# A change to a kernel

A Trainium2 kernel in raw Bass. Each change is traced through the code before it is run; then its result is given, and at the end why.

## The inputs

From the reference program:

~~~python
D_MODEL = 1024
BATCH = 1
SEQ = 1024
DEPTH = 1
CTX_LEN = 256
GRID_W = 64
MIX_WIDTH = D_MODEL
HY_WIDTH = MIX_WIDTH // 2
HG_WIDTH = MIX_WIDTH - HY_WIDTH
HG_HEADS = 4
HG_HEAD_DIM = HG_WIDTH // HG_HEADS
HY_ORDER = 2
HY_SHORT = 3
HY_BANDS = 16
HY_POS_DIM = 2 * HY_BANDS + 1
HY_FILTER_HIDDEN = 64
HY_DECAY_TARGET = 1e-2
HY_FAST_DECAY = 0.3
HY_SLOW_DECAY = 1.5
HY_WINDOW_SHIFT = 0.05
CHUNK = 64
N_EXPERTS = 16
CAPACITY_FACTOR = 2
EXPERT_FF = 2 * D_MODEL
IN_COLS = 3 * HY_WIDTH + 5 * HG_WIDTH
EPS = 1e-6
DEPTH_2 = 2
MIX_W = D_MODEL
FOURIER_W = MIX_W // 4
FOURIER_GROUPS = 4
FOURIER_GD = FOURIER_W // FOURIER_GROUPS
POOL_W = MIX_W // 4
POOL_WINDOWS = (2, 4, 8, 16)
POOL_GD = POOL_W // len(POOL_WINDOWS)
ATTN_W = MIX_W - FOURIER_W - POOL_W
QK_DIM = 64
V_DIM = 2 * QK_DIM
N_HEADS = ATTN_W // V_DIM
QK_W = N_HEADS * 2 * QK_DIM
Q_BLOCK = 128
ROPE_THETA = 10000.0
A_OFF = 0
B_OFF = A_OFF + FOURIER_W
Q_OFF = B_OFF + POOL_W
K_OFF = Q_OFF + QK_W
def setup_inputs(seed=0):
    out = dict(first_inputs(seed))
    for name, value in second_inputs(seed + 1).items():
        if name != "x":
            out[name + "_2"] = value
    return out
def setup_inputs(seed=0):
    import zlib
    import numpy as np
    out = dict(_drawn_inputs(seed))
    spreads = {}
    factors = {'ctx': 8.0,
     'c_ctx': 8.0,
     'hy_conv_b': 5.138,
     'hy_pos_b1': 3.801,
     'hy_freq1': 8.0,
     'hy_pos_b2': 3.218,
     'hy_freq2': 8.0,
     'hy_norm_g': 5.101,
     'hg_lb': 5.534,
     'hg_norm_g': 7.145,
     'norm2_g': 4.88,
     'ctx_2': 2.706,
     'norm_g_2': 4.217,
     'qk_norm_g_2': 8.0,
     'lam_vecs_2': 8.0,
     'subln_g_2': 7.177}
    for name, (base, spread) in spreads.items():
        noise = np.random.default_rng([zlib.crc32(name.encode()), seed]).standard_normal(out[name].shape)
        drawn = base * np.exp(spread * noise) if base else spread * noise
        out[name] = jnp.asarray(drawn.astype(out[name].dtype))
    for name, factor in factors.items():
        out[name] = (out[name] * factor).astype(out[name].dtype)
    return out
~~~

## The kernel

This version passes the check below. Parts that the changes do not touch are left out, as marked.

~~~python
import math
from contextlib import ExitStack, contextmanager
import concourse.bass as bass
import numpy as np
from concourse import mybir
F32 = mybir.dt.float32
F32R = mybir.dt.float32r
BF16 = mybir.dt.bfloat16
U32 = mybir.dt.uint32
ALU = mybir.AluOpType
ACT = mybir.ActivationFunctionType
AX = mybir.AxisListType.X
P = 128
D = 1024
KD = D // P
SEQ = 1024
NT = SEQ // P
CTX = 256
NC_ = CTX // P
# ... lines 20 to 23 left out
HY = 512
HG_HEADS = 4
LEVELS = 7
# ... lines 27 to 38 left out
QK = 64
# ... lines 40 to 61 left out
        self.load = [Lane(self.sem(f"load_done_{i}")) for i in range(12)]
# ... lines 63 to 73 left out
        self.core, self.nc, self.name = core, core.nc, name
# ... lines 75 to 79 left out
    def sb(self, name, shape, dt=F32):
        return self.stack.enter_context(self.nc.sbuf_tensor(f"{self.name}_{name}", shape, dt))
# ... lines 82 to 85 left out
        core = self.core
# ... lines 87 to 94 left out
        core = self.core
        mine, core.used_sems = core.used_sems, []
# ... lines 97 to 115 left out
    nc.tensor.matmul(out, lhs[0], rhs[0], start=start, stop=False)
    nc.tensor.matmul(out, lhs[0], rhs[1], start=False, stop=False)
    return nc.tensor.matmul(out, lhs[1], rhs[0], start=False, stop=stop)
# ... lines 119 to 124 left out
AT_A, N_A = offsets(VEC_A)
AT_B, N_B = offsets(VEC_B)
# ... lines 127 to 143 left out
        bias = st.sb("bias", [2, len(groups) * BANK])
        pos, pos_w1, pos_w2 = st.sb("pos", [POS, SEQ]), st.sb("pos_w1", [POS, HFF]), st.sb("pos_w2", [HFF, HFF])
        lin, turns, wave = (st.sb(k, [HFF, SEQ]) for k in ("lin", "turns", "wave"))
        bank = st.banks(8)
# ... lines 148 to 333 left out
        self.core, self.nc = core, core.nc
        self.raw = [st.sb(f"raw{i}", [P, KD, BANK]) for i in range(self.RING)]
        self.rows = [st.sb(f"rows{i}", [2, BANK]) for i in range(self.ROWS)]
        self.bank = st.banks(2)
        self.done, self.copied = (core.sem(f"late_{k}") for k in ("product", "rows_copied"))
        self.lane, self.kept = core.load[9:9 + self.RING], core.hstore[0:self.ROWS]
    def load(self, sp, j):
        if j >= self.RING:
            sp.wait_ge(self.done, j - self.RING + 1)
        sp.dma_start(self.raw[j % self.RING][:, :, :], late_weights(self.core, LATE_EARLY + j, 0, KD)
                     ).then_inc(self.lane[j % self.RING].sem, 16)
# ... lines 345 to 370 left out
def stage_front(core, name, segs, order, groups, rope=None, space=None, late=None, given=None, follow=False):
    nc, io = core.nc, core.io
    tiles = [None] * (NT + NC_)
    for src, sc, sh, t0 in segs:
# ... lines 375 to 381 left out
    for i, (g, _) in enumerate(jobs):
# ... lines 383 to 388 left out
    R = len(turned_of)
# ... lines 390 to 396 left out
    RX, RS, NB, KP = 4, 6, 4, 4
    with Stage(core, name) as st:
# ... lines 399 to 411 left out
        bank = st.banks(8)
# ... lines 413 to 452 left out
        with st.block() as block:
# ... lines 454 to 577 left out
            def _(act):
                def measure_first(t):
# ... lines 580 to 583 left out
                    nc.scalar.activation(rms1[:, t:t + 1], ss1[:, t:t + 1], ACT.Sqrt, bias=core.eps[:, 0:1],
                                         scale=1.0 / D).then_inc(rooted1, 1)
                def measure(t):
# ... lines 587 to 593 left out
                    nc.scalar.activation(rms[:, t:t + 1], ss[:, t:t + 1], ACT.Sqrt, bias=core.eps[:, 0:1],
                                         scale=1.0 / D).then_inc(rms_done, 1)
# ... lines 596 to 626 left out
                def root(a):
                    act.wait_ge(summed, a + 1)
                    nc.scalar.activation(heads_rms[:, a, :], heads_rms[:, a, :], ACT.Sqrt, bias=core.eps[:, 0:1],
                                         scale=1.0 / QK).then_inc(rooted, 1)
# ... lines 631 to 676 left out
            def _(pe):
# ... lines 678 to 701 left out
                def job(i):
# ... lines 703 to 710 left out
                    for k in range(KD):
                        if i == first[g]:
                            pe.wait_ge(low, KD * g + k + 1)
                        if kind == "ch":
                            lhs, rhs = w[:, k, a * P:(a + 1) * P], hT[:, k, b:b + m]
                        else:
                            lhs, rhs = hT[:, k, a * P:(a + 1) * P], w[:, k, b:b + m]
# ... lines 718 to 735 left out
            def _(dve):
# ... lines 737 to 772 left out
                def split_low(g, k):
                    dve.wait_ge(high, KD * g + k + 1)
                    nc.vector.tensor_tensor(w.low[:, k, :], raw[:, k, :], w.high[:, k, :].bitcast(F32), ALU.subtract).then_inc(low, 1)
                def evacuate(i):
# ... lines 777 to 780 left out
                    nc.vector.tensor_copy(out[o % RS][:, 0:m], bank[i % NB][:, 0:m]).then_inc(copied_v, 1)
# ... lines 782 to 842 left out
def stage_filter(core, name="filter"):
    nc, io = core.nc, core.io
    HF = NT // 2
    RS = 6
    with Stage(core, name) as st:
# ... lines 848 to 860 left out
        bank = st.banks(8)
# ... lines 862 to 867 left out
        with st.block() as block:
# ... lines 869 to 934 left out
            def _(act):
                act.wait_ge(waves, 32)
                nc.scalar.activation(hs[0:HFF, :], wave[0:HFF, :], ACT.Copy)
                nc.scalar.activation(wave_high[HFF:P, :], wave[HFF:P, :], ACT.Copy).then_inc(high, 1)
                for o in range(2):
                    act.wait_ge(wfold, o + 1)
                    nc.scalar.activation(w_high[:, o, :, :], w_fold[:, o, :, :], ACT.Copy).then_inc(whigh, 1)
# ... lines 942 to 949 left out
            def _(pool):
                core.pool(pool, nc.gpsimd.memset(ones[:, :], 1.0))
                nc.gpsimd.memset(w_low[HFF:P, :, :, :].bitcast(F32), 0.0).then_inc(ones_set, 1)
                for i, (o, f, s) in enumerate(pairs):
                    pool.wait_ge(scaled, 2 * (i + 1))
                    for m in range(2):
# ... lines 956 to 959 left out
                        nc.gpsimd.tensor_tensor(out[n % RS][:, :], a[i % 2][:, :], b[i % 2][:, :],
                                                ALU.subtract if m else ALU.add).then_inc(final, 1)
            @block.vector
            def _(dve):
                step = lambda ins: core.dve(dve, ins)
                def fold_weights(o):
                    nc.vector.tensor_tensor(w_fold[:, o, 0, :], w_in[:, o, 0, :], w_in[:, o, 1, :], ALU.add)
                    nc.vector.tensor_tensor(w_fold[:, o, 1, :], w_in[:, o, 0, :], w_in[:, o, 1, :], ALU.subtract).then_inc(wfold, 1)
                def split_weights(o):
                    dve.wait_ge(whigh, o + 1)
                    nc.vector.tensor_tensor(w_low[0:HFF, o, :, :], w_fold[0:HFF, o, :, :], w_high[0:HFF, o, :, :].bitcast(F32),
                                            ALU.subtract).then_inc(wsplit, 1)
# ... lines 972 to 1001 left out
                def scale(i):
# ... lines 1003 to 1017 left out
                nc.vector.tensor_tensor(hs[HFF:P, :], wave[HFF:P, :], wave_high[HFF:P, :].bitcast(F32), ALU.subtract).then_inc(split, 1)
# ... lines 1019 to 1040 left out
def stage_hyena(core, name="hyena"):
# ... lines 1042 to 1044 left out
    with Stage(core, name) as st:
# ... lines 1046 to 1056 left out
        bank = st.banks(8)
# ... lines 1058 to 1065 left out
        with st.block() as block:
# ... lines 1067 to 1078 left out
            def _(pool):
                nc.gpsimd.memset(ones[:, :], 1.0).then_inc(ones_set, 1)
                for o in range(2):
                    for c in range(CH):
# ... lines 1083 to 1088 left out
                        nc.gpsimd.tensor_tensor(fs[n % 2][1][:, :], lo, hi, ALU.subtract).then_inc(folded, 1)
                    for f in range(NT):
# ... lines 1091 to 1093 left out
                        nc.gpsimd.tensor_tensor(pq[1][:, f, :], prod[2][:, :], prod[3][:, :],
                                                ALU.subtract).then_inc(filtered, 1)
            @block.scalar
            def _(act):
                for o in range(2):
                    for c in range(CH):
                        for s in range(2):
                            n = 2 * (o * CH + c) + s
                            act.wait_ge(turned, n + 1)
                            nc.scalar.activation(u[s][:, :, c * P:(c + 1) * P],
                                                 bank[n % 2][:, :].rearrange("p (j c) -> p j c", c=P),
                                                 ACT.Copy).then_inc(u_ready, 1)
# ... lines 1106 to 1116 left out
                    for c in range(CH):
# ... lines 1118 to 1121 left out
                        nc.scalar.activation(bsb[:, :], bank[2 + 2 * (n % 3) + 1][:, :], ACT.Copy).then_inc(b_copied, 1)
                        if o:
                            act.wait_ge(y_done, c + 1)
                            core.act(act, nc.scalar.activation(mix[CH + c][:, :], mix[2 * CH + c][:, :], ACT.Square))
                            nc.scalar.activation(mix[c][:, :], mix[2 * CH + c][:, :], ACT.Copy,
                                                 scale=core.col_a[:, AT_A["hy_norm_g"] + c:AT_A["hy_norm_g"] + c + 1]
# ... lines 1128 to 1131 left out
                nc.scalar.activation(core.hy_rms[:, :], bank[0][:, 0:NT], ACT.Sqrt, bias=core.eps[:, 0:1],
                                     scale=1.0 / HY).then_inc(rooted, 1)
# ... lines 1134 to 1242 left out
def stage_hgrn(core, name="hgrn"):
    nc, io = core.nc, core.io
    H, TL = HG_HEADS, NT + NC_
    ORDER = [[NT + c for c in range(NC_)] + list(range(NT)), [NT + c for c in reversed(range(NC_))] + list(reversed(range(NT)))]
    STEPS = TL - 1
    SB = 4
    NSB = -(-2 * STEPS // SB)
    WITH_TILE = [[], [0], [1, 2], [3, 4]]
    UT = NT // 2
    NP = 2 * LEVELS
    NB = 2
    NLP, LSLOTS, LATE_AHEAD = 4 * LATE_EARLY, 7, 12
    with Stage(core, name) as st:
        z = [st.sb(f"z{d}", [P, TL * P]) for d in range(2)]
        gates, X = st.sb("gates", [P, TL, P]), st.sb("x", [P, 2, TL, P])
# ... lines 1258 to 1264 stand in the diff
        qh = [[st.sb(f"qh{d}{i}", [P, NT, P]) for d in range(2)] for i in range(2)]
        kh = [st.sb(f"kh{d}", [P, TL, P]) for d in range(2)]
        dec = [[st.sb(f"dec{d}{i}", [P, TL]) for d in range(2)] for i in range(2)]
        S = [[st.sb(f"s{d}{i}", [P, NT, P]) for d in range(2)] for i in range(2)]
        s0 = st.sb("s0", [P, P])
        R = [st.sb(f"r{i}", [P, NP, UT, P]) for i in range(2)]
        kt = [st.sb(f"kt{i}", [P, SB, P]) for i in range(2)]
        masked = [st.sb(f"masked{i}", [P, 4, P]) for i in range(4)]
        ob = [st.sb(f"ob{i}", [P, P]) for i in range(4)]
        v = st.sb("v", [P, TL, BANK])
        mask = st.sb("mask", [P, 4 * NB, P])
        bank = st.banks(8)
        (inputs, zeroed, qscaled, fdone, gdone, xdone, ddk, ek, khd, turned, kts, ds, sdone, dd, ed,
         rd, prod, maskd, odone, ocopied) = (st.sem(x) for x in (
             "inputs", "zeroed", "q_scaled", "f", "log_f", "x", "carry_exponent", "carry_exp",
             "carried", "turned", "kt", "ds", "state", "exponent", "exp", "level", "product", "masked", "o", "o_copied"))
        sdone_f, log_k = st.sem("sigmoid"), st.sem("log_k")
        late_used, late_done, late_copied = (st.sem(x) for x in ("late_used", "late_done", "late_copied"))
# ... lines 1283 to 1290 stand in the diff
            step = half + (d if side == 0 else -d)
            return bass.AP(at.tensor, at.offset, [list(at.ap[0]), [2 * half, UT << l], [step, 2], [1, half]])
        def middles(side, l, u):
            half, d = P >> l + 1, TL * P
            at = X[:, side, u % 2 * UT, half - 1 + side:P]
            step = 1 + d if side == 0 else -1 - d
            return bass.AP(at.tensor, at.offset, [list(at.ap[0]), [2 * half, UT << l], [step, 2], [0, half]])
# ... lines 1298 to 1314 stand in the diff
                    row = (12 + h) * P
                    sp.dma_start(q_[h % 2][:, :, :], core.proj_t[row:row + P, 0:SEQ].rearrange("p (t c) -> p t c", c=P)
                                 ).then_inc(core.load[2 + h % 2].sem, 16)
                def late_pair(q):
                    if q >= LSLOTS:
                        sp.wait_ge(late_used, q - LSLOTS + 1)
# ... lines 1321 to 1327 stand in the diff
                sp.dma_start(mask[:, :, :], io["t_pair_masks"].rearrange("p (i t) -> p i t", t=P)).then_inc(inputs, 16)
                for q in range(LSLOTS, NLP):
                    late_pair(q)
                for i in range(LATE_EARLY):
# ... lines 1332 to 1344 stand in the diff
                    sp.wait_ge(core.hstore[4 + i].sem, core.hstore[4 + i].at(1))
            @block.gpsimd
            def _(pool):
                nc.gpsimd.memset(carry[:, :, :], 1.0).then_inc(zeroed, 1)
                pool.wait_ge(zeroed, 1)
                nc.gpsimd.memset(carry[:, :, 0:1], 0.0).then_inc(zeroed, 1)
            @block.scalar
            def _(act):
                def forget_gates(h):
# ... lines 1354 to 1370 stand in the diff
                    else:
# ... lines 1372 to 1385 stand in the diff
                    nc.scalar.activation(qh[h % 2][0][:, :, :], X[:, 0, 0:NT, :], ACT.Exp).then_inc(ek, 1)
                    act.wait_ge(ddk, 2 * h + 2)
                    nc.scalar.activation(dec[h % 2][1][:, :], whole1[:, :], ACT.Exp, scale=-1.0)
                    nc.scalar.activation(kh[1][:, :, :], KX[:, 1, :, :], ACT.Exp)
                    nc.scalar.activation(qh[h % 2][1][:, :, :], qh[h % 2][1][:, :, :], ACT.Exp).then_inc(ek, 1)
                def level(u, j):
                    act.wait_ge(dd, u * NP + j + 1)
                    r = R[u % 2][:, j, :, :]
                    nc.scalar.activation(r, r, ACT.Exp).then_inc(ed, 1)
                def kt_copy(h, k):
                    n = h * NSB + k
                    m = len(batch(k))
# ... lines 1398 to 1412 stand in the diff
                kt_copy(0, 0)
                for j in range(6, 10):
                    level(0, j)
                kt_copy(0, 1)
                for j in range(10, NP):
                    level(0, j)
                for k in range(2, NSB):
                    kt_copy(0, k)
                for i in range(LATE_EARLY):
# ... lines 1422 to 1457 stand in the diff
            def _(pe):
                def turn(h, k):
# ... lines 1460 to 1469 stand in the diff
                    n = h * NSB + k
                    pe.wait_ge(kts, n + 1)
                    if n >= 2:
                        h0, k0 = divmod(n - 2, NSB)
                        pe.wait_ge(sdone, h0 * 2 * STEPS + batch(k0)[-1] + 1)
                    for j, s in enumerate(batch(k)):
                        d, i = divmod(s, STEPS)
                        last = nc.tensor.matmul(bank[6 + n % 2][:, j * P:(j + 1) * P], kt[n % 2][:, j, :],
                                                v[:, ORDER[d][i], h * P:(h + 1) * P], start=True, stop=True)
# ... lines 1479 to 1487 stand in the diff
                        for i in range(4):
                            nc.tensor.matmul(o, masked[m % 4][:, i, :], v[:, t, h * P:(h + 1) * P],
                                             start=(b + i == 0), stop=False)
# ... lines 1491 to 1510 left out
                for k in range(NSB):
                    if k + 1 < NSB:
                        turn(0, k + 1)
                    state(0, k)
                late_pairs(LATE_AHEAD, NLP)
                pe.wait_ge(late_copied, LATE_EARLY)
# ... lines 1517 to 1522 stand in the diff
                        for b in range(NB):
                            m = NB * (h * NT + t) + b
                            if m >= 3:
                                pe.wait_ge(maskd, m - 2)
# ... lines 1527 to 1533 stand in the diff
                            last.then_inc(prod, 1)
                            if b == 0 and a:
                                out(h, t - 1)
# ... lines 1537 to 1545 left out
            def _(dve):
                step = lambda ins: core.dve(dve, ins)
                def keys(h):
                    b = h % 2
                    if h >= 2:
                        dve.wait_ge(prod, NB * NT * (h - 1))
                    for d in range(2 if h == 0 else 0):
                        dve.wait_ge(sdone_f, d + 1)
                        nc.vector.tensor_scalar(z[d][:, :], z[d][:, :], core.lb[:, 1, d * 4:d * 4 + 1], core.lb[:, 0, d * 4:d * 4 + 1],
# ... lines 1555 to 1562 stand in the diff
                    dve.wait_ge(gdone, i + 1)
                    if i < 1:
                        dve.wait_ge(zeroed, 2)
                    if h:
                        dve.wait_ge(ek, i - 1)
                    scan = nc.vector.tensor_tensor_scan(flat(X[:, d, :, :]), flat(carry[:, :, :]), flat(gates[:, :, :]), 0.0,
                                                        ALU.mult, ALU.subtract if d else ALU.add)
                    if d:
                        step(scan)
                        scan = nc.vector.tensor_tensor(whole1[:, :], X[:, 1, :, P - 1], last1[:, :], ALU.subtract)
                    scan.then_inc(xdone, 1)
                    dve.wait_ge(xdone, i + 1)
                    dve.wait_ge(log_k, i + 1)
                    step(nc.vector.scalar_tensor_tensor(KX[:, d, :, :], KX[:, d, :, :], -100.0, X[:, d, :, :], ALU.max, ALU.subtract))
                    if h:
                        dve.wait_ge(turned, NSB * (h - 1) + (STEPS - 1) // SB + 1 if d == 0 else NSB * h)
                    if d == 0:
                        nc.vector.tensor_tensor(kh[d][:, :, :], X[:, 0, :, P - 1:P].to_broadcast([P, TL, P]), KX[:, 0, :, :],
                                                ALU.add).then_inc(ddk, 1)
                    else:
                        nc.vector.tensor_tensor(qh[b][d][:, :, :], X[:, 1, 0:NT, :],
                                                whole1[:, 0:NT].unsqueeze(2).to_broadcast([P, NT, P]),
                                                ALU.subtract).then_inc(ddk, 1)
                def carried(h):
                    b = h % 2
                    dve.wait_ge(qscaled, h + 1)
                    for d in range(2):
                        dve.wait_ge(ek, 2 * h + d + 1)
                        nc.vector.tensor_tensor(qh[b][d][:, :, :], qh[b][d][:, :, :], q_[b][:, :, :], ALU.mult).then_inc(khd, 1)
                def exponents(u, j):
                    if u >= 2 and j == 0:
                        dve.wait_ge(prod, NB * UT * (u - 1))
                    side, l, _ = level_of(j)
                    if side == 0:
                        nc.vector.tensor_tensor(pieces(j, u), middles(side, l, u), halves(KX, side, l, u), ALU.add).then_inc(dd, 1)
# ... lines 1598 to 1609 stand in the diff
                    for j, s in enumerate(batch(k)):
                        d, i = divmod(s, STEPS)
                        new = bank[6 + n % 2][:, j * P:(j + 1) * P]
                        to = s0[:, :] if i == 0 else S[h % 2][d][:, ORDER[d][i + 1], :]
# ... lines 1614 to 1621 left out
                def masks(h, t, b):
                    n = h * NT + t
                    m = NB * n + b
                    dve.wait_ge(prod, m + 1)
                    if n >= 2:
                        dve.wait_ge(odone, n - 1)
                    nc.vector.tensor_tensor(masked[m % 4][:, :, :], bank[m % 3][:, :].rearrange("p (i t) -> p i t", t=P),
                                            mask[:, 4 * b:4 * b + 4, :], ALU.mult).then_inc(maskd, 1)
                keys(0)
                sums(0, 0)
                sums(0, 1)
                for j in range(6):
                    exponents(0, j)
                carried(0)
                for j in range(6, NP):
# ... lines 1637 to 1698 stand in the diff
            core.load[2 + j].close(H // 2)
        for j in range(4):
            core.hstore[j].close(H * NT // 4)
# ... lines 1702 to 1705 left out
def stage_mix_norm(core, raw, yo, hT, logits, name="mixout"):
    nc, io = core.nc, core.io
    H = HG_HEADS
    WP = 4
    RY, RX = 3, 4
    with Stage(core, name) as st:
# ... lines 1712 to 1725 left out
        bank = st.banks(7)
# ... lines 1727 to 1732 left out
        with st.block() as block:
            @block.sync
            def _(sp):
# ... lines 1736 to 1753 left out
                def load_hyena(t0, t1, sem):
# ... lines 1755 to 1778 left out
            def _(act):
                def head(t):
# ... lines 1781 to 1784 left out
                    nc.scalar.activation(rms[:, t, :], ss[:, t, :], ACT.Sqrt, bias=core.eps[:, 0:1],
                                         scale=1.0 / P).then_inc(rooted, 1)
                    act.wait_ge(core.load[2 + t % 2].sem, core.load[2 + t % 2].at(t // 2 + 1))
                    nc.scalar.activation(g[t % 2][:, :], g[t % 2][:, :], ACT.Silu).then_inc(silu, 1)
                def place(t):
                    act.wait_ge(turned, t + 1)
                    nc.scalar.activation(yT[:, 4:8, t * P:(t + 1) * P],
                                         bank[0][:, :].rearrange("p (k t) -> p k t", t=P), ACT.Copy,
                                         scale=core.col_a[:, AT_A["hg_norm_g"]:AT_A["hg_norm_g"] + 1]).then_inc(placed, 1)
# ... lines 1794 to 1797 left out
                    nc.scalar.activation(y[t % RY].high[:, :, :], yT[:, :, t * P:(t + 1) * P], ACT.Copy).then_inc(y_high, 1)
                def measure(t):
                    act.wait_ge(added, 2 * t + 2)
                    core.act(act, nc.scalar.activation(junk, x1[t % RX], ACT.Square, accum_out=xss[:, t:t + 1]))
                    nc.scalar.activation(xrms[:, t:t + 1], xss[:, t:t + 1], ACT.Sqrt, bias=core.eps[:, 0:1],
                                         scale=1.0 / D).then_inc(xrooted, 1)
# ... lines 1804 to 1810 left out
                for p in range(WP):
                    act.wait_ge(core.load[8 + p % 2].sem, core.load[8 + p % 2].at(p // 2 + 1))
                    raw_, hi, _ = w_piece(p)
                    nc.scalar.activation(hi, raw_, ACT.Copy).then_inc(w_high, 1)
# ... lines 1815 to 1883 left out
            def _(dve):
# ... lines 1885 to 1921 left out
                for p in range(WP):
                    dve.wait_ge(w_high, p + 1)
                    raw_, hi, lo = w_piece(p)
                    nc.vector.tensor_tensor(lo, raw_, hi.bitcast(F32), ALU.subtract).then_inc(w_low, 1)
# ... lines 1926 to 1938 left out
            def _(pool):
                def low(t):
                    pool.wait_ge(y_high, t + 1)
                    nc.gpsimd.tensor_tensor(y[t % RY].low[:, :, :], yT[:, :, t * P:(t + 1) * P],
                                            y[t % RY].high[:, :, :].bitcast(F32), ALU.subtract).then_inc(y_low, 1)
# ... lines 1944 to 1975 left out
def stage_router(core, scores, raw, late, name="router"):
    nc, io = core.nc, core.io
    ROUNDS = CAP // 8
    with Stage(core, name) as st:
# ... lines 1980 to 1988 left out
        bank = st.banks(4)
# ... lines 1990 to 1994 left out
        with st.block() as block:
# ... lines 1996 to 2051 left out
            def _(dve):
# ... lines 2053 to 2055 left out
                nc.vector.tensor_tensor(aff[:, :, :], lg, mx[:, :].unsqueeze(2).to_broadcast([P, NT, E]),
                                        ALU.subtract).then_inc(less, 1)
# ... lines 2058 to 2074 left out
                nc.vector.tensor_scalar(rank[:, :], rank[:, :], 1.0, None, ALU.subtract).then_inc(ranked, 1)
# ... lines 2076 to 2088 left out
def stage_moe(core, raw, yo, follow, name="moe"):
    nc, io = core.nc, core.io
    RW, RP = len(raw), 3
    with Stage(core, name) as st:
# ... lines 2093 to 2099 left out
        bank = st.banks(8)
# ... lines 2101 to 2107 left out
        with st.block() as block:
# ... lines 2109 to 2118 left out
            def _(pool):
# ... lines 2120 to 2125 left out
                def split_x(e):
                    for half in range(2):
# ... lines 2128 to 2130 left out
                        nc.gpsimd.tensor_tensor(xgT.low[:, c, :], xw[:, c, :], xgT.high[:, c, :].bitcast(F32),
                                                ALU.subtract).then_inc(xplaced, 1)
# ... lines 2133 to 2216 left out
            def _(act):
                def split_high(u):
# ... lines 2219 to 2223 left out
                    for s in range(2):
                        x, hi, _ = half_piece(u, s)
                        nc.scalar.activation(hi, x, ACT.Copy).then_inc(high, 1)
# ... lines 2227 to 2311 left out
def stage_attend(core, l, tiles_q, y_att, ahead, name):
    nc, io = core.nc, core.io
    TL = NT + NC_
# ... lines 2315 to 2330 left out
    with Stage(core, name) as st:
# ... lines 2332 to 2340 left out
        turn_bank, value_bank = st.banks(2)
        scored, bounded, exped, inverted, scaled, mixed, turned, placed, odone, ocopied, vectors, lsum, lexp, lam = (
# ... lines 2343 to 2345 left out
        with st.block() as block:
# ... lines 2347 to 2368 left out
            def _(pe):
                def score(i, m):
                    h, t, k0, k1 = items[i]
# ... lines 2372 to 2424 left out
            def _(act):
                def exps(i, m):
# ... lines 2427 to 2430 left out
                    nc.scalar.activation(p[i % (LAG + 1)][m][:, 0:n], scores[m][:, 0:n], ACT.Exp,
                                         bias=nb[:, i, m:m + 1], accum_out=sums[:, i, m:m + 1]).then_inc(exped, 1)
# ... lines 2433 to 2462 left out
            def _(dve):
# ... lines 2464 to 2481 left out
                for i in range(steps + 1):
                    g = finished(i - 1)
                    if g is not None:
                        h, i0 = groups[g]
                        t0 = items[i0][1]
# ... lines 2487 to 2505 left out
def stage_mix2(core, l, segs, a, tab, y_att, y_mix, raw, name):
    nc, io = core.nc, core.io
    TL = sum(n for _, n in segs)
# ... lines 2509 to 2511 left out
    with Stage(core, name) as st:
# ... lines 2513 to 2528 left out
        bank = st.banks(8)
# ... lines 2530 to 2547 left out
        with st.block() as block:
# ... lines 2549 to 2660 left out
            def _(act):
# ... lines 2662 to 2672 left out
                for i, (cs, c, t0, nt) in enumerate(fjobs):
# ... lines 2674 to 2685 left out
                    if i == 3:
                        act.wait_ge(summed, NM)
                        nc.scalar.activation(rms[:, :], bank[6][:, 0:HEADS2 * TL], ACT.Sqrt, bias=core.eps[:, 0:1],
                                             scale=1.0 / P).then_inc(rooted, 1)
# ... lines 2690 to 2774 left out
        bank = st.banks(8)
# ... lines 2776 to 2868 left out
    core = Core(nc, io, tap)
    with core.stack:
        core.ident = core.keep("ident", [P, P])
        core.col_a, core.col_b = core.keep("col_a", [P, N_A]), core.keep("col_b", [P, N_B])
        core.col_c = core.keep("col_c", [HFF, 4])
        core.lb = core.keep("lb", [P, 2, 8])
        core.mod1 = core.keep("mod1", [P, 48, 2])
        core.mod2 = [core.keep(f"mod2_{l}", [P, 24, 2]) for l in range(2)]
        core.sc = [core.keep(f"sc{i}", [P, 8]) for i in range(7)]
        core.eps, core.silu = core.keep("eps", [P, 1]), core.keep("silu", [P, 32])
        core.hy_rms, core.hy_rstd = core.keep("hy_rms", [P, NT]), core.keep("hy_rstd", [P, NT])
        core.moe_idx, core.moe_gate = core.keep("moe_idx", [P, E], U32), core.keep("moe_gate", [P, E])
        core.mod_rows = [core.dram("mod_rows1", [2, 48 * P]), core.dram("mod_rows2", [2, 24 * P]),
                         core.dram("mod_rows3", [2, 24 * P])]
# ... lines 2883 to 2887 left out
    core.hy_wave = core.dram("hy_wave", [HFF, SEQ])
# ... lines 2889 to 2899 left out
    core.proj_t = core.dram("proj_t", [24 * P, TOK])
    core.vg = core.dram("vg", [TOK, 2 * BANK])
# ... lines 2902 to 2917 left out
    core.spectra = core.dram("spectra", [2, 2, SEQ, HY])
    stage_filter(core)
def run_hyena(core, out):
    core.mix_t = core.dram("mix_t", [D, SEQ])
    stage_hyena(core)
def run_hgrn(core, out):
    core.hg_o = core.dram("hg_o", [SEQ, HG_HEADS * P])
    stage_hgrn(core)
def run_moe(core, out):
    core.x1 = core.dram("x1", [SEQ, D])
    core.xn2 = core.dram("xn2", [SEQ, D])
    core.scattered = core.sem("moe_scattered")
    core.shared = Stage(core, "shared")
    with Stage(core, "first_head") as sf:
        core.head_parts = [sf.sb(k, [P, 2, TOK], F32R) for k in ("q", "k_high", "k_low")]
        core.head_v = sf.sb("v", [P, NT + NC_, P])
    core.z = core.shared.sb("z", [P, ZN])
# ... lines 2935 to 2969 left out
def run_second_front(core, l, space=None, given=None):
# ... lines 2971 to 2973 left out
        core.x2 = core.dram("x2", [SEQ, D])
        core.x3, core.ctx3 = core.dram("x3", [SEQ, D]), core.dram("ctx3", [CTX, D])
        core.a_tok, core.b_t = core.dram("a_tok", [TOK, 256]), core.dram("b_t", [256, TOK])
        core.v_tok = core.dram("v_tok", [TOK, BANK])
        core.q_parts, core.k_high, core.k_low = (core.dram(k, [2 * HEADS2, P, TOK]) for k in ("q_parts", "k_high", "k_low"))
        core.gate_t = core.dram("gate_t", [D, TOK])
# ... lines 2980 to 2999 left out
def run_second(core, out, l):
# ... lines 3001 to 3004 left out
        run_second_front(core, l, given=(front_raw, [core.z[:, i * D:(i + 1) * D] for i in range(4)], 0))
# ... lines 3006 to 3008 left out
    TL = NT + nctx
# ... lines 3010 to 3062 left out
    masks = []
# ... lines 3064 to 3102 left out
~~~

## The check

Each version is built for the chip and then run in the instruction-level simulator with its race detector on. The run must end, and the outputs must be finite and agree with the reference within bounds. A version can fail by a data race, a semaphore race, a deadlock, NaN or inf, wrong values, a read of memory that it has not written, or a refusal by the build. The simulator fills memory that was never written with NaN and refuses most reads of bytes that still belong to an earlier tile. The race detector takes semaphore waits and drains, with what follows from them, as order. Queue order serves between TensorE's matmuls and transposes, except in the row-tile case below; on another engine it does not order a compute instruction's write after an earlier compute instruction's read, whatever the distance. It also counts as data races, when nothing orders them, two engines on one PSUM bank and 32-partition quadrant, reads included; two matmuls from different row tiles of one tiling mode into one bank and quadrant; and two Pool instructions in which different Q7 cores both read or both write the same 16 partitions, the cores being counted from each operand's start partition. A wait on an engine's compute instruction covers its earlier compute instructions. Most reads of SBUF or PSUM bytes last written under another tensor's name are refused, padding included.

## Change 1, to the kernel above

~~~diff
--- before.py
+++ after.py
@@ -1258,7 +1258,6 @@
         carry, whole1 = st.sb("carry", [P, TL, P]), st.sb("whole1", [P, TL])
         last1 = st.sb("last1", [P, TL])
         KX = st.sb("kx", [P, 2, TL, P])
-        k1 = st.sb("k1", [P, NT, P])
         late_rows_ = st.sb("late_rows", [2, LATE_EARLY * BANK])
         ksum = [st.sb(f"ksum{i}", [P, NT, P]) for i in range(2)]
         q_ = [st.sb(f"q{i}", [P, NT, P]) for i in range(2)]
@@ -1283,8 +1282,8 @@
         spare = R[1][:, :, :, :].rearrange("p j t c -> p j (t c)")
         late_row = late_rows_[:, :]
         def level_of(j):
-            side, l = divmod(j, LEVELS)
-            return side, l, P >> l + 1
+            k, l = divmod(j, LEVELS)
+            return 1 - k, l, P >> l + 1
         def halves(tile, side, l, u):
             half, d = P >> l + 1, TL * P
             at = tile[:, side, u % 2 * UT, 0:P]
@@ -1298,17 +1297,21 @@
         def pieces(j, u):
             _, l, half = level_of(j)
             return R[u % 2][:, j, :, :].rearrange("p t (b s i) -> p (t b) s i", s=2, i=half)
+        def turn_bank(n):
+            return 5 if n < NSB and n % 2 else 4
         def batch(k):
             return range(SB * k, min(SB * k + SB, 2 * STEPS))
         with st.block() as block:
             @block.sync
             def _(sp):
-                def load(h):
+                def load_z(h):
                     for d in range(2):
                         if h:
                             sp.wait_ge(xdone, 2 * (h - 1) + d + 1)
+                            sp.wait_ge(log_k, 2 * (h - 1) + d + 1)
                         row = (16 + 4 * d + h) * P
                         sp.dma_start(z[d][:, :], core.proj_t[row:row + P, :]).then_inc(core.load[d].sem, 16)
+                def load_q(h):
                     if h >= 2:
                         sp.wait_ge(prod, NB * NT * (h - 1))
                         sp.wait_ge(khd, 2 * (h - 1))
@@ -1321,7 +1324,8 @@
                     i, k = divmod(2 * q, KD)
                     sp.dma_start(spare[:, 2 * (q % LSLOTS):2 * (q % LSLOTS) + 2, :], late_weights(core, i, k, k + 2)
                                  ).then_inc(core.load[4 + q % LSLOTS].sem, 16)
-                load(0)
+                load_z(0)
+                load_q(0)
                 for q in range(LSLOTS):
                     late_pair(q)
                 sp.dma_start(v[:, :, :], core.vg[:, 0:BANK].rearrange("(t p) c -> p t c", p=P)).then_inc(inputs, 16)
@@ -1332,13 +1336,17 @@
                     sp.wait_ge(late_copied, i + 1)
                     sp.dma_start(late_rows(core, i), late_row[0:2, i * BANK:(i + 1) * BANK]).then_inc(core.hstore[4 + i].sem, 16)
                 for h in range(H):
+                    if h == 0:
+                        load_z(1)
                     if h + 1 < H:
-                        load(h + 1)
+                        load_q(h + 1)
                     for t in range(NT):
                         n = h * NT + t
                         sp.wait_ge(ocopied, n + 1)
                         sp.dma_start(core.hg_o[t * P:(t + 1) * P, h * P:(h + 1) * P], ob[n % 4][:, :]
                                      ).then_inc(core.hstore[n % 4].sem, 16)
+                        if t == UT + 1 and h + 2 < H:
+                            load_z(h + 2)
                 for j in range(4):
                     sp.wait_ge(core.hstore[j].sem, core.hstore[j].at(H * NT // 4))
                 for i in range(LATE_EARLY):
@@ -1354,17 +1362,17 @@
                     for d in range(2):
                         c = d * 4 + h
                         act.wait_ge(core.load[d].sem, core.load[d].at(h + 1))
-                        core.act(act, nc.scalar.activation(KX[:, d, :, :], z[d][:, :].rearrange("p (t c) -> p t c", c=P),
-                                                           ACT.Sigmoid, scale=-1.0))
                         if h == 0:
                             nc.scalar.activation(z[d][:, :], z[d][:, :], ACT.Sigmoid).then_inc(sdone_f, 1)
                         else:
                             core.act(act, nc.scalar.activation(z[d][:, :], z[d][:, :], ACT.Sigmoid))
                             nc.scalar.activation(z[d][:, :], z[d][:, :], ACT.Identity, bias=core.lb[:, 0, c:c + 1],
                                                  scale=core.lb[:, 1, c:c + 1]).then_inc(fdone, 1)
+                def queries(h):
                     act.wait_ge(core.load[2 + h % 2].sem, core.load[2 + h % 2].at(h // 2 + 1))
                     core.act(act, nc.scalar.activation(q_[h % 2][:, :, :], q_[h % 2][:, :, :], ACT.Silu))
                     nc.scalar.activation(q_[h % 2][:, :, :], q_[h % 2][:, :, :], ACT.Copy, scale=float(P) ** -0.5).then_inc(qscaled, 1)
+                def forward_logs(h):
                     act.wait_ge(fdone, 2 * h + 2)
                     if h:
                         act.wait_ge(xdone, 2 * h)
@@ -1372,14 +1380,15 @@
                         act.wait_ge(zeroed, 2)
                     nc.scalar.activation(gates[:, :, :], z[0][:, :].rearrange("p (t c) -> p t c", c=P), ACT.Ln).then_inc(gdone, 1)
                     for d in range(2):
-                        nc.scalar.activation(KX[:, d, :, :], KX[:, d, :, :], ACT.Ln, scale=core.lb[:, 1, d * 4 + h:d * 4 + h + 1]
-                                             ).then_inc(log_k, 1)
-                def carried(h):
+                        nc.scalar.activation(KX[:, d, :, :], z[d][:, :].rearrange("p (t c) -> p t c", c=P), ACT.Ln, bias=1.0,
+                                             scale=-1.0).then_inc(log_k, 1)
+                def backward_logs(h):
                     f = z[1][:, :].rearrange("p (t c) -> p t c", c=P)
                     act.wait_ge(xdone, 2 * h + 1)
                     nc.scalar.activation(last1[:, :], f[:, :, P - 1], ACT.Ln)
                     nc.scalar.activation(gates[:, :, 0:1], carry[:, :, 0:1], ACT.Copy)
                     nc.scalar.activation(gates[:, :, 1:P], f[:, :, 0:P - 1], ACT.Ln).then_inc(gdone, 1)
+                def carried(h):
                     act.wait_ge(ddk, 2 * h + 1)
                     nc.scalar.activation(dec[h % 2][0][:, :], X[:, 0, :, P - 1], ACT.Exp)
                     nc.scalar.activation(kh[0][:, :, :], kh[0][:, :, :], ACT.Exp)
@@ -1398,15 +1407,18 @@
                     act.wait_ge(turned, n + 1)
                     if n >= 2:
                         act.wait_ge(ds, n - 1)
-                    nc.scalar.activation(kt[n % 2][:, 0:m, :], bank[4 + n % 2][:, 0:m * P].rearrange("p (s k) -> p s k", k=P),
+                    nc.scalar.activation(kt[n % 2][:, 0:m, :], bank[turn_bank(n)][:, 0:m * P].rearrange("p (s k) -> p s k", k=P),
                                          ACT.Copy).then_inc(kts, 1)
                 def o_copy(h, t):
                     n = h * NT + t
                     act.wait_ge(odone, n + 1)
                     if n >= 4:
                         act.wait_ge(core.hstore[n % 4].sem, core.hstore[n % 4].at(n // 4))
-                    nc.scalar.activation(ob[n % 4][:, :], bank[3][:, 0:P], ACT.Copy).then_inc(ocopied, 1)
+                    nc.scalar.activation(ob[n % 4][:, :], bank[3 + 2 * (n % 2)][:, 0:P], ACT.Copy).then_inc(ocopied, 1)
                 forget_gates(0)
+                queries(0)
+                forward_logs(0)
+                backward_logs(0)
                 carried(0)
                 for j in range(6):
                     level(0, j)
@@ -1422,36 +1434,44 @@
                     act.wait_ge(late_done, i + 1)
                     nc.scalar.activation(late_row[0:2, i * BANK:(i + 1) * BANK], bank[i][0:2, :], ACT.Copy).then_inc(late_copied, 1)
                 for h in range(H):
-                    u, t = 2 * h, 0
-                    for j in range(10):
+                    u, more = 2 * h, h + 1 < H
+                    for j in range(8):
                         level(u + 1, j)
                     o_copy(h, 0)
-                    for j in range(10, NP):
+                    for j in range(8, NP):
                         level(u + 1, j)
                     o_copy(h, 1)
-                    if h + 1 < H:
-                        forget_gates(h + 1)
+                    if more:
+                        if h == 0:
+                            forget_gates(1)
+                        queries(h + 1)
+                        forward_logs(h + 1)
                     o_copy(h, 2)
+                    if more:
+                        backward_logs(h + 1)
+                        carried(h + 1)
+                        for j in range(2):
+                            level(u + 2, j)
                     o_copy(h, 3)
-                    more = h + 1 < H
                     if more:
-                        carried(h + 1)
-                        for j in range(4):
-                            level(u + 2, j)
-                        kt_copy(h + 1, 0)
-                        for j in range(4, 8):
+                        for j in range(2, 7):
                             level(u + 2, j)
                     o_copy(h, 4)
                     if more:
-                        for j in range(8, NP):
+                        for j in range(7, 10):
                             level(u + 2, j)
-                        kt_copy(h + 1, 1)
+                        kt_copy(h + 1, 0)
+                        for j in range(10, NP):
+                            level(u + 2, j)
                     o_copy(h, 5)
                     if more:
+                        kt_copy(h + 1, 1)
                         kt_copy(h + 1, 2)
-                        kt_copy(h + 1, 3)
                     o_copy(h, 6)
                     if more:
+                        kt_copy(h + 1, 3)
+                        if h + 2 < H:
+                            forget_gates(h + 2)
                         kt_copy(h + 1, 4)
                     o_copy(h, 7)
             @block.tensor
@@ -1460,10 +1480,10 @@
                     n = h * NSB + k
                     pe.wait_ge(khd, 2 * h + batch(k)[-1] // STEPS + 1)
                     if n >= 2:
-                        pe.wait_ge(kts, n - 1)
+                        pe.wait_ge(kts, n - 1 if n < NSB else n)
                     for j, s in enumerate(batch(k)):
                         d, i = divmod(s, STEPS)
-                        last = nc.tensor.transpose(bank[4 + n % 2][:, j * P:(j + 1) * P], kh[d][:, ORDER[d][i], :],
+                        last = nc.tensor.transpose(bank[turn_bank(n)][:, j * P:(j + 1) * P], kh[d][:, ORDER[d][i], :],
                                                    core.ident[:, :])
                     last.then_inc(turned, 1)
                 def state(h, k):
@@ -1479,9 +1499,9 @@
                     last.then_inc(ds, 1)
                 def out(h, t):
                     n = h * NT + t
-                    if n:
-                        pe.wait_ge(ocopied, n)
-                    o = bank[3][:, 0:P]
+                    if n >= 2:
+                        pe.wait_ge(ocopied, n - 1)
+                    o = bank[3 + 2 * (n % 2)][:, 0:P]
                     for b in range(NB):
                         m = NB * n + b
                         pe.wait_ge(maskd, m + 1)
@@ -1517,6 +1537,7 @@
                 for u in range(2 * H):
                     h, second = divmod(u, 2)
                     pe.wait_ge(rd, LEVELS * (u + 1))
+                    pe.wait_ge(ed, NP * (u + 1))
                     for a in range(UT):
                         t = second * UT + a
                         riders = WITH_TILE[a] if second and h + 1 < H else []
@@ -1527,7 +1548,7 @@
                             for i in range(4):
                                 l = 4 * b + i
                                 if l < LEVELS:
-                                    lhs, rhs = R[u % 2][:, l, a, :], R[u % 2][:, LEVELS + l, a, :]
+                                    lhs, rhs = R[u % 2][:, LEVELS + l, a, :], R[u % 2][:, l, a, :]
                                 else:
                                     lhs, rhs = ksum[h % 2][:, t, :], q_[h % 2][:, t, :]
                                 last = nc.tensor.matmul(bank[m % 3][:, i * P:(i + 1) * P], lhs, rhs, start=True, stop=True)
@@ -1555,8 +1576,7 @@
                                                 ALU.mult, ALU.add).then_inc(fdone, 1)
                     dve.wait_ge(fdone, 2 * h + 2)
                     f0, f1 = (z[d][:, 0:SEQ].rearrange("p (t c) -> p t c", c=P) for d in range(2))
-                    step(nc.vector.tensor_scalar(k1[:, :, :], f1, -1.0, 1.0, ALU.mult, ALU.add))
-                    step(nc.vector.scalar_tensor_tensor(ksum[b][:, :, :], f0, 1.0, k1[:, :, :], ALU.subtract, ALU.subtract))
+                    step(nc.vector.scalar_tensor_tensor(ksum[b][:, :, :], f0, -2.0, f1, ALU.add, ALU.add))
                 def sums(h, d):
                     b, i = h % 2, 2 * h + d
                     flat = lambda ap: ap.rearrange("p t c -> p (t c)")
@@ -1598,12 +1618,10 @@
                     else:
                         nc.vector.tensor_tensor(pieces(j, u), halves(X, side, l, u), middles(side, l, u), ALU.subtract).then_inc(dd, 1)
                 def level(u, j):
-                    side, l, _ = level_of(j)
-                    if side:
-                        dve.wait_ge(ed, u * NP + j + 1)
-                        b, t0 = u // 2 % 2, u % 2 * UT
-                        r = R[u % 2][:, j, :, :]
-                        nc.vector.tensor_tensor(r, r, q_[b][:, t0:t0 + UT, :], ALU.mult).then_inc(rd, 1)
+                    dve.wait_ge(ed, u * NP + j + 1)
+                    b, t0 = u // 2 % 2, u % 2 * UT
+                    r = R[u % 2][:, j, :, :]
+                    nc.vector.tensor_tensor(r, r, q_[b][:, t0:t0 + UT, :], ALU.mult).then_inc(rd, 1)
                 def carry_state(h, k):
                     n = h * NSB + k
                     dve.wait_ge(ds, n + 1)
@@ -1637,62 +1655,78 @@
                     exponents(0, j)
                 for k in range(NSB):
                     carry_state(0, k)
-                    for j in range(3 * k, min(3 * k + 3, NP)):
+                    for j in range(2 * k, min(2 * k + 2, LEVELS)):
                         level(0, j)
                 dve.wait_ge(inputs, 32)
                 for h in range(H):
-                    u = 2 * h
-                    for a in range(UT):
-                        for b in range(NB):
-                            masks(h, a, b)
-                            for i in range(4 * a + 2 * b, 4 * a + 2 * b + 2):
-                                for j in range(2 * i, min(2 * i + 2, NP)):
-                                    exponents(u + 1, j)
-                                if i >= 2:
-                                    level(u + 1, i - 2)
-                        if a == UT - 1 and h + 1 < H:
-                            keys(h + 1)
-                    more = h + 1 < H
+                    u, more = 2 * h, h + 1 < H
+                    masks(h, 0, 0)
+                    for j in range(4):
+                        exponents(u + 1, j)
+                    masks(h, 0, 1)
+                    for j in range(4, 8):
+                        exponents(u + 1, j)
+                    for j in range(2):
+                        level(u + 1, j)
+                    masks(h, 1, 0)
+                    for j in range(8, 11):
+                        exponents(u + 1, j)
+                    for j in range(2, 4):
+                        level(u + 1, j)
+                    masks(h, 1, 1)
+                    for j in range(11, NP):
+                        exponents(u + 1, j)
+                    level(u + 1, 4)
+                    masks(h, 2, 0)
+                    for j in range(5, LEVELS):
+                        level(u + 1, j)
+                    if more:
+                        keys(h + 1)
+                    masks(h, 2, 1)
                     if more:
                         sums(h + 1, 0)
-                    masks(h, UT, 0)
+                    masks(h, 3, 0)
                     if more:
                         sums(h + 1, 1)
-                    masks(h, UT, 1)
+                    masks(h, 3, 1)
                     if more:
-                        for j in range(6):
+                        for j in range(2):
                             exponents(u + 2, j)
-                    masks(h, UT + 1, 0)
+                    masks(h, 4, 0)
+                    if more:
+                        for j in range(2, 5):
+                            exponents(u + 2, j)
+                    masks(h, 4, 1)
                     if more:
                         carried(h + 1)
-                        exponents(u + 2, 6)
-                        exponents(u + 2, 7)
-                    masks(h, UT + 1, 1)
+                        for j in range(5, 8):
+                            exponents(u + 2, j)
+                    masks(h, 5, 0)
                     if more:
-                        for j in range(8, NP):
+                        for j in range(8, 11):
                             exponents(u + 2, j)
                         carry_state(h + 1, 0)
-                        level(u + 2, 0)
-                        level(u + 2, 1)
-                    masks(h, UT + 2, 0)
+                    masks(h, 5, 1)
                     if more:
-                        for j in range(2, 5):
+                        for j in range(11, NP):
+                            exponents(u + 2, j)
+                        for j in range(2):
                             level(u + 2, j)
-                    masks(h, UT + 2, 1)
+                    masks(h, 6, 0)
                     if more:
                         carry_state(h + 1, 1)
-                        level(u + 2, 5)
-                        level(u + 2, 6)
+                        for j in range(2, 4):
+                            level(u + 2, j)
+                    masks(h, 6, 1)
+                    if more:
                         carry_state(h + 1, 2)
-                    masks(h, UT + 3, 0)
-                    if more:
-                        for j in range(7, 10):
+                        for j in range(4, LEVELS):
                             level(u + 2, j)
-                    masks(h, UT + 3, 1)
+                    masks(h, 7, 0)
                     if more:
                         carry_state(h + 1, 3)
-                        for j in range(10, NP):
-                            level(u + 2, j)
+                    masks(h, 7, 1)
+                    if more:
                         carry_state(h + 1, 4)
         for j in range(2):
             core.load[j].close(H)
~~~

### Trace

1. Hunks, in order.
 - `k1` is dropped (SBUF shrinks).
 - `level_of` maps j 0..6 to side 1 and 7..13 to side 0.
 - `turn_bank(n)`: bank 5 for odd n below NSB, else bank 4.
 - SP `load` splits into `load_z` (extra `log_k` wait) and `load_q`. `load_z(h+2)` is issued at t=5.
 - ACT `KX` becomes Ln(1-f) read from `z`. `forget_gates`, `queries`, `forward_logs`, `backward_logs` and `carried` are separate.
 - `o_copy` and `out` alternate banks 3 and 5, with the wait loosened to `ocopied >= n-1`.
 - ACT head loop reordered.
 - `turn` waits `kts` at n for n>=5.
 - PE adds an `ed` wait and swaps lhs/rhs indices.
 - `ksum` in one DVE instruction.
 - DVE `level` loses its side test and runs for 7 j only. DVE loop reordered.

2. Arithmetic. Old `ksum` = (f0-1)-(1-f1) = f0+f1-2; the new one is (f0-2)+f1, the same value up to about 1e-7. Old `KX` = ln(lb1·sigmoid(-z)). With f = lb1·sigmoid(z)+lb0 and lb1 = 1-lb0 this equals ln(1-f), and ACTIVATE computes func(scale·in+bias) with -1 and 1. Cancellation costs about 6e-8 absolute in k. Can f round to 1 and give Ln(0) = -inf? The following DVE `-100.0 ... ALU.max` bounds it. Could f exceed 1 and give NaN? The lines that form `core.lb` are left out. If lb1 is the rounded 1-lb0, the sum rounds to at most 1. Some residual doubt stays. The float bias 1.0 on Ln: the Trainium skill (ScalarE) allows immediates or [128,1] pointers for scale and bias, so it is legal for the engine.

3. Side swap. `exponents` takes side from `level_of`, so R slots 0..6 hold side 1 and 7..13 side 0. Old PE: lhs = side 0, rhs = side 1. New PE: lhs `R[.., LEVELS + l]` = side 0, rhs `R[.., l]` = side 1. The q multiply fell on side 1; it now falls on j 0..6. `rd` rises 7 per u: before the loop 2k..2k+1 for k=0..3 capped at 7; in u+1: 0-1, 2-3, 4, 5-6; in u+2: 0-1, 2-3, 4-6. `pe.wait_ge(rd, LEVELS*(u+1))` is met. Slots 7..13 are finished by ACT only; does `rd` cover them? It does not, but `pe.wait_ge(ed, NP*(u+1))` does. ACT issues 14 per u: 0-7, 8-13 for u+1; 0-1, 2-6, 7-9, 10-13 for u+2. Closed.

4. R reuse. `exponents(u, 0)` waits `prod` 8(u-1): for u+2 that is 16h+8, the end of the half's products, and `masks(h,3,1)` has already required it. R[1] as `spare` for late weights: `exponents(1,0)` follows `masks(0,0,0)`, whose `prod` 1 comes after PE's late pairs. Closed.

5. z lifetime. Readers of head h: ACT gates Ln, both KX Lns, DVE `ksum`, ACT `last1` and backward gates. `load_z(h+1)` on z[0] waits `xdone` 2h+1 (after `ksum` and `gdone` 2h+1) and `log_k` 2h+1. On z[1] it waits `xdone` 2h+2 (after `gdone` 2h+2, which covers the backward logs) and `log_k` 2h+2. The `log_k` waits cover the KX read. Loads: head 0, head 1 at h=0, head 2 at n=5, head 3 at n=13: four per lane, matching `close(H)`. Lane increments are ordered, since each load follows work after the previous wait.

6. KX lifetime. `forward_logs(h+1)` overwrites KX while DVE `exponents(u+1, 7..13)` read side 0. ACT has passed `level(u+1,13)`, which waits `dd` for the last of them. ACT's own earlier read of KX[:,1] in `carried(h)` needs order too: that read precedes `ek`, DVE `carried` waits `ek`, and later `dd` and `turned` waits on ACT follow DVE's queue past it. DVE clamps KX after `log_k` i+1.

7. X lifetime, a same-engine write after read on DVE. `sums(h+1,0)` scans into X after `exponents(u+1,13)` read it. Is there a wait? `gdone` comes from ACT's forward Ln, queued after ACT waited `dd` for j=13, so the chain DVE→ACT→DVE exists. ACT's reads of X are covered by `ek` i-1: 2h+1 for d=0, 2h+2 for d=1. `gates`: forward waits `xdone` 2h for h>0; backward waits `xdone` 2h+1. `last1` is rewritten after `xdone` of the next head's d=0, later than its read.

8. PSUM banks. Head 0 turns use 4,5,4,5,4 with `kts >= n-1`, freeing the batch two earlier. n=5 uses bank 4 with `kts >= 5`, so copy 4 is done; n=6 waits 6, and so on. Out n=1 writes bank 5, last read by kt_copy n=3; `state(0,3)` on PE waited `kts` 4. After head 0 no turn uses bank 5. Late rows are copied before the products through `late_copied`. `out` n waits `ocopied` n-1, that is copies 0..n-2, and n-2 is the previous user of its bank. `masked[m%4]`: `odone >= n-1` covers n-2. Products m%3 keep `maskd` m-2.

9. q_ and ksum. `load_q(h)` for h>=2 waits `prod` 16(h-1) and `khd` 2(h-1); DVE levels read q_ before `rd`, hence before `prod`. `carried` waits `qscaled` ahead of every level of that head. `keys` waits `prod` for the old ksum. `fdone` comes from DVE in head 0, then from ACT after ACT waited 2, so the increments are ordered.

10. Deadlock, first half of h=0. DVE: masks m=0, exponents 0-3, m=1, exponents 4-7, levels 0-1, m=2, 8-10, levels 2-3, m=3, 11-13, level 4, m=4, levels 5-6, `keys(1)`. `keys(1)` waits `fdone` 4; ACT's `forget_gates(1)` follows `o_copy(0,1)`, needing `out(0,1)`, which PE issues after product m=4 and which waits `maskd` 4, already given. `sums(1,0)` waits ACT `forward_logs(1)`, no further PE work. `sums(1,1)` waits `backward_logs` after `o_copy(0,2)`: `out(0,2)` waits `maskd` 6, given by m=5 before `sums(1,0)`. `masks(3,0)` needs `prod` 7 and `odone` 2. Closed.

11. Second half. The exact rider lines are left out; `WITH_TILE` gives batch 0 at t=5, 1-2 at t=6, 3-4 at t=7. ACT: o3, levels 2-6, o4, levels 7-9, kt0, levels 10-13, o5, kt1, kt2, o6, kt3, forget, kt4, o7. `carry_state(0)` follows exponents 10, so ACT can reach kt0 (needs exponents up to 9), and PE `state` 0 needs product m=11 (`maskd` 9) and, ahead of it, `out(4)` (`maskd` 10, given by masks(4,1) before `carry_state(0)`). `out(5)` waits `maskd` 12, given by masks(5,1) after `carry_state(0)`. `carry_state(1)` follows masks(6,0); kt1 needs o5 and levels 10-13, whose exponents precede it. `carry_state(2)` waits state 2 at t=6, kt2 right after kt1. `carry_state(3)`: `out(6)` waits `maskd` 14, given by masks(6,1); kt3 follows o6. kt4 sits behind `forget_gates(h+2)`, whose load SP issued after `ocopied` n=5 local with `xdone` and `log_k` already met. If a turn runs one ahead of its state, `kts >= n` still asks only for the preceding copy, which needs a turn and an older state already issued. No cycle is found.

12. Later heads. At h=1 the same trips use `forget_gates(2)` done in head 0; at h=2 `forget_gates(3)` was done in head 1 and no new z load is issued; at h=3 `more` is false and the work for a next head falls away, counts still 14 and 7 per u.

13. Weighing. The riskiest new access is the reload of `z` while KX is now read from it, closed by `sp.wait_ge(log_k, ...)`. Next comes the out tile in bank 5, closed by the head-0-only `turn_bank` and the `kts` wait. The remaining doubts are the unseen `core.lb` values inside Ln(1-f) and the unseen rider lines. No fault was established; the forecast is a pass.

Verdict before the run: it passes the check (chance of passing: 84 in 100).

### Result

The version produced NaN or inf.

~~~text
NonfiniteError: dt.float32@hgrn_z0_set:[[1280, 128], [1, 1280]]_acted has 3248 nonfinite elements, 1.982421875%
~~~

## Trying a fix

The message names `hgrn_z0`, 128 partitions by 1280 columns, and 3248 of 163840 activation results, the printed 1.98 per cent. That fits the new `KX` Ln, which reads `z[0]` with `bias=1.0, scale=-1.0`. The gates Ln of the same f stood before the change. Where a large factor on `hg_lb` likely leaves lb1 small, or the sigmoid saturates, f rounds to 1 and the Ln takes 0, giving -inf. Step 2 trusted the later `-100.0` maximum, but the activation's own result is already nonfinite. The old sigmoid(-z) avoided the subtraction. A repair must keep the argument positive before Ln. Lessening the scale by 2**-22 does so for both directions and all heads, without restoring the second sigmoid or its buffer lifetime. `ksum` takes no logarithm.

~~~diff
--- before.py
+++ after.py
@@ -1382,5 +1382,5 @@
                     for d in range(2):
                         nc.scalar.activation(KX[:, d, :, :], z[d][:, :].rearrange("p (t c) -> p t c", c=P), ACT.Ln, bias=1.0,
-                                             scale=-1.0).then_inc(log_k, 1)
+                                             scale=2.0 ** -22 - 1.0).then_inc(log_k, 1)
                 def backward_logs(h):
                     f = z[1][:, :].rearrange("p (t c) -> p t c", c=P)
~~~

At f = 1 the argument becomes 2**-22, about 2.4e-7, so Ln is finite; one fp32 step above 1 stays positive as well. The price is at most about 2.4e-7 absolute added to k, a few times the rounding of f itself. No wait, count or space changes. The remaining risks are a larger excess of f over 1 from the unseen `core.lb`, tight output bounds, and a later fault hidden by this stop. Chance of passing: 77 in 100.

The patched version passed the check.

The run confirms that the lessened scale keeps every Ln argument it met positive, and that the waits, banks and outputs of the rest hold in the check; it was not run on a chip. It does not tell whether f only reached 1 or had passed it slightly. For these inputs the patch cures the fault and keeps the whole change, at up to about 2.4e-7 added to k. The lines that form `core.lb` are left out, so an f further above 1 could still give a negative argument. A `bias` slightly above 1 was another place to mend. The `-100.0` clamp stays, though no finite result here can now come near it.

## Why change 1 failed

The clamp, `-100.0 ... ALU.max`, is a later DVE instruction, and the check refuses a nonfinite value where ScalarE writes it. This rule comes from the message, not from the chip. Before the change, this Ln took the direct complement, scaled by lb1, and did not subtract a rounded f from 1.

The message does not say whether the values were -inf or NaN. Chip harm is unclear: a -inf would meet the clamp, while the effect of `max` on a NaN was not tried.

The trace in hindsight. Step 2 is where it went wrong. It asked whether f could round to 1 and closed the question with "The following DVE `-100.0 ... ALU.max` bounds it", as if the check looked only after the clamp.

The step also claimed a sum of at most 1 if lb1 is the rounded 1-lb0, which assumes that the table's Sigmoid never exceeds 1. The Trainium skill (ScalarE: Activation LUTs) gives Sigmoid a generation budget of 40 ULP, so that was unchecked.

The printed code showed the risk: the removed lines formed the complement directly by `ACT.Sigmoid, scale=-1.0`, and the inputs scale `hg_lb` by 5.534, which can push gates towards 1. Step 13 still named the doubt about `core.lb` inside Ln(1-f), but ranked the reload of `z` as riskiest and forecast a pass. The conclusions on order and banks in steps 3 to 12 agree with the pass of the patched version.

To carry over. When a change replaces a directly computed complement by 1 - f inside a logarithm, evaluate the argument in fp32 at f = 1 and, where an approximated function may exceed its bound, just above 1. A clamp in a later instruction does not protect the logarithm's own output from a check on intermediates.
